# A change to a kernel

A Trainium2 kernel in raw Bass. Each change is traced through the code before it is run; then its result is given, and at the end why.

## The inputs

From the reference program:

~~~python
D_MODEL = 1024
BATCH = 1
SEQ = 256
DEPTH = 1
DEC_BATCH = 8
DEC_SEQ = 4
PAST_LEN = 1024
PAGE_SIZE = 128
CONV_CH = D_MODEL // 2
CONV_K = 3
N_HEADS = 8
N_KV_HEADS = 2
GROUP = N_HEADS // N_KV_HEADS
HEAD_DIM = 64
CMP_STRIDE = 16
CMP_LEN = 2 * CMP_STRIDE
CMP_HIDDEN = 2 * HEAD_DIM
SEL_BLOCK = 64
SEL_TOPN = 16
WINDOW = 512
BAND_BLOCK = 128
Q_BLOCK = 128
ROPE_THETA = 10000.0
PEER_HEADS = 8
PEER_NKEYS = 128
PEER_EXPERTS = PEER_NKEYS * PEER_NKEYS
PEER_QDIM = 256
PEER_HALF = PEER_QDIM // 2
PEER_TOPK = 16
PEER_BLOCK = 128
RMS_EPS = 1e-6
NEG = -1e30
FORCE_BONUS = 1e4
Q_W = N_HEADS * HEAD_DIM
KV_W = N_KV_HEADS * HEAD_DIM
IN_SIZES = (CONV_CH, CONV_CH, CONV_CH, Q_W, KV_W, KV_W, KV_W, KV_W, KV_W, KV_W, 3 * N_HEADS, 2 * D_MODEL)
IN_WIDTH = sum(IN_SIZES)
kernel_name = 'hybrid_shortconv_nsa_peer_step'
~~~

The reference program's inputs, by name, type and shape:

~~~text
x_prompt: float32 [1, 256, 1024]
x_sample: float32 [8, 4, 1024]
cache_cmp_k: float32 [1, 80, 128, 2, 64]
cache_cmp_v: float32 [1, 80, 128, 2, 64]
cache_slc_k: float32 [1, 80, 128, 2, 64]
cache_slc_v: float32 [1, 80, 128, 2, 64]
cache_win_k: float32 [1, 8, 512, 2, 64]
cache_win_v: float32 [1, 8, 512, 2, 64]
state_conv: float32 [1, 8, 2, 512]
page_table: int32 [8, 8]
norm_mix: float32 [1, 1024]
w_in: float32 [1, 1024, 4888]
conv_w: float32 [1, 3, 512]
cmp_pos_k: float32 [1, 32, 64]
cmp_w1_k: float32 [1, 32, 64, 128]
cmp_b1_k: float32 [1, 128]
cmp_w2_k: float32 [1, 128, 64]
cmp_pos_v: float32 [1, 32, 64]
cmp_w1_v: float32 [1, 32, 64, 128]
cmp_b1_v: float32 [1, 128]
cmp_w2_v: float32 [1, 128, 64]
q_norm: float32 [1, 64]
k_norm_cmp: float32 [1, 64]
k_norm_slc: float32 [1, 64]
k_norm_win: float32 [1, 64]
w_out_conv: float32 [1, 512, 1024]
w_out_nsa: float32 [1, 512, 1024]
w_o: float32 [1, 1024, 1024]
norm_ffn: float32 [1, 1024]
peer_wq: float32 [1, 1024, 2048]
peer_sub_keys: float32 [1, 8, 2, 128, 128]
peer_u: float32 [1, 16384, 1024]
peer_v: float32 [1, 16384, 1024]
~~~

## The kernel

This version passes the check below. Parts that the changes do not touch are left out, as marked.

~~~python
from contextlib import ExitStack
import numpy as np
import concourse.bass as bass
from concourse import mybir
D = 1024
SEQ = 256
NB = 8
NQ = 4
PAST = 1024
PAGE = 128
NPOOL = 80
NH, NG, R = 8, 2, 4
# ... lines 13 to 17 left out
PH, PK, PTOP = 8, 128, 16
EPS = 1e-6
NEG = -1e30
P = 128
NS = NB * NQ
NT = SEQ + NS
KC = D // P
TILES = [(0, P), (P, P), (2 * P, NS)]
QKV = 12 * HD + 4 * NG * HD + 3 * NH
PIECES = [(0, 512), (512, 512), (1024, QKV - 1024)]
PAGES = PAST // PAGE
SETB = 4
# ... lines 30 to 37 stand in the diff
I32 = mybir.dt.int32
U32 = mybir.dt.uint32
# ... lines 40 to 43 left out
W_TOK, W_CONV, W_MG, W_YC, W_YN, W_O, W_Q, W_U, W_V, W_END = 0, 12, 24, 40, 44, 48, 56, 72, 200, 328
def columns(parts):
    at, out = 0, {}
# ... lines 47 to 56 left out
AR, USED = columns([("a", 10752), ("b", 6984), ("qnT", 1024), ("qrT", 1024), ("qbn", 256), ("qbr", 256), ("ksT", NT),
                    ("kwT", NT), ("z", 4 * NT), ("oT", 4 * NT), ("up", 4 * 258), ("us", 4 * NB * 6), ("vnew", 768),
                    ("kcT", 4 * P + 16), ("vc", 9 * P), ("sec", 256), ("hid", 256), ("kcn", 5 * P),
                    ("vset", 6144), ("kring", 1536), ("xcp", 512), ("rr", 2 * NT)])
# ... lines 61 to 76 stand in the diff
            return ctx.enter_context(nc.sbuf_tensor(name, shape, dt))
        def sem(name):
            return ctx.enter_context(nc.semaphore(name))
        ps = ctx.enter_context(nc.psum_tensor("ps", [P, 8, 512], F32))
        aux = sb("aux", [P, AUX])
# ... lines 82 to 92 stand in the diff
        rg = aux[:, STATS + 96 + 9 * NH:STATS + 102 + 9 * NH]
        bias = aux[:, STATS + 102 + 9 * NH:STATS + 104 + 9 * NH]
        def C(name, n=P):
            a, b = CONST[name]
            return cst[0:n, a:b]
        def M(name):
            a, b = SMALL[name]
            return sml[:, a:b]
        def ar(name, lo=0, n=None):
            a, b = AR[name]
            return arena[:, a + lo:(b if n is None else a + lo + n)]
        def rt(name):
            a, b = RT[name]
            return arena[:, UP0 + a:UP0 + b]
        def over(x, axis, n):
            y = x.unsqueeze(axis)
            shape = list(y.shape)
            shape[axis] = n
            return y.broadcast_to(shape)
# ... lines 112 to 118 stand in the diff
        tmpq = ar("b", 3 * QKV + 1536, 768)
        xsq = ar("b", 0, KC * NT).rearrange("p (k n) -> p k n", k=KC)
        xsq2 = ar("vset", 0, KC * NT).rearrange("p (k n) -> p k n", k=KC)
# ... lines 122 to 131 left out
        qbn = ar("qbn").rearrange("p (b m) -> p b m", b=NB)
        qbr = ar("qbr").rearrange("p (b m) -> p b m", b=NB)
# ... lines 134 to 136 left out
        up = ar("up").rearrange("p (k n) -> p k n", k=4)
# ... lines 138 to 141 left out
        sec, hid = ar("sec"), ar("hid")
# ... lines 143 to 147 left out
        S = Sems()
        ring_in = [sem(f"ring_in{i}") for i in range(RING)]
        def link_on(eng, s):
            count = [0]
            def link(ins):
                count[0] += 1
                ins.then_inc(s, 1)
                eng.wait_ge(s, count[0])
# ... lines 156 to 158 left out
        def load_chunks(eng, i):
# ... lines 160 to 162 left out
            for j in range(16):
                page = eng.value_load(ptab[0:1, 16 * t + j:16 * t + j + 1], min_val=0, max_val=NPOOL - 1)
                eng.dma_start(xc[:, i % 3, j, :, :, :].rearrange("p k g c -> p (k g c)"),
                              A["cache_cmp_" + "kv"[v]][bass.ds(page, 1)].rearrange("o p c -> (o p) c")).then_inc(S[f"xc_in{i % 6}"], 16)
        def load_keys(eng, b, h):
# ... lines 168 to 174 left out
            if h == 2:
                eng.dma_start(kplaces[b % 4][2], A["cache_win_kT"][b]).then_inc(S[f"k_in{b % 4}_2"], 16)
                return
            for p in range(4):
                at = b * PAGES + 4 * h + p
# ... lines 180 to 191 stand in the diff
        @block.sync
        def _(sp):
# ... lines 194 to 202 stand in the diff
                    sp.dma_start(ring[:, i % RING, 0:2 * w], A[f"wtok{i // 4}"][i % 4]).then_inc(ring_in[i % RING], 16)
                    return
                src = A["wT"][i - W_CONV] if i < W_YC else A["wout"][i - W_YC]
                sp.dma_start(ring[:, i % RING, :], src).then_inc(ring_in[i % RING], 16)
            for i in range(W_CONV):
                load(i)
                if i == RING - 1:
                    sp.dma_start(ar("a", 0, 4096), A["w1"]).then_inc(S["w1_in"], 16)
                    sp.wait_ge(S["ptab_in"], 16)
# ... lines 212 to 215 left out
            for i in range(W_CONV, W_U):
# ... lines 217 to 228 left out
                if i == W_YN - 1:
                    sp.dma_start(xT[:, :, :], A["xT"]).then_inc(S["x_again"], 16)
                    for b in range(4, NB):
                        load_keys(sp, b, 1)
# ... lines 233 to 258 stand in the diff
                for b4 in range(SETB):
                    b = SETB * s + b4
                    for p in range(PAGES):
                        page = pool.value_load(ptab[0:1, b * PAGES + p:b * PAGES + p + 1], min_val=0, max_val=NPOOL - 1)
                        pool.dma_start(vset[s][:, (b4 * 8 + p) * P:(b4 * 8 + p + 1) * P],
                                       A["cache_slc_v"][bass.ds(page, 1)].rearrange("o p c -> (o p) c")).then_inc(S[f"v_in{s}"], 16)
                    pool.dma_start(vset[s][:, 4096 + b4 * 512:4096 + (b4 + 1) * 512].rearrange("p (t c) -> p t c", t=4),
                                   A["cache_win_v"][b].rearrange("(t p) c -> p t c", p=P)).then_inc(S[f"v_in{s}"], 16)
# ... lines 267 to 274 left out
            pool.wait_ge(S["comp_mm"], 10)
            load_values(1)
# ... lines 277 to 292 stand in the diff
            act.dma_start(sml[:, :], A["smalls"]).then_inc(S["smalls_in"], 16)
            for i in range(4):
                act.wait_ge(S[f"x_in{i}"], 16)
                act.activation(xsq[:, 2 * i:2 * i + 2, :], xT[:, 2 * i:2 * i + 2, :], ACT.Square).then_inc(S["x_squared"], 1)
            act.wait_ge(S["x_var"], 1)
            act.activation(rr[:, 1, :], rr[:, 0, :], ACT.Sqrt).then_inc(S["x_std"], 1)
            act.wait_ge(S["ptab_in"], 16)
            load_chunks(act, 2)
            for p, (c0, w) in enumerate(PIECES):
                act.wait_ge(S["slots_used"], 4 * (p + 1))
                for t, (n0, n) in enumerate(TILES):
                    act.activation(ptok[0:n, t, c0:c0 + w], ps[0:n, 3 * (p % 2) + t, 0:w], ACT.Copy).then_inc(S["tok_copied"], 1)
# ... lines 305 to 309 left out
            for t, (n0, n) in enumerate(TILES):
# ... lines 311 to 319 left out
                for v, src in enumerate([qr[0:n, 640:768], ptok[0:n, t, C_VS + P:C_VS + 2 * P]]):
                    done = S[["k_rows_out", "rows_out"][v]]
                    if t < 2:
                        act.dma_start(O[["kw", "vw"][v]][n0:n0 + n, :], src).then_inc(done, 16)
# ... lines 324 to 326 left out
                if t < 2:
                    act.activation(qnT[:, :, n0:n0 + n], ps[:, 0, :].rearrange("p (r n) -> p r n", r=R), ACT.Copy)
                    act.activation(qrT[:, :, n0:n0 + n], ps[:, 1, :].rearrange("p (r n) -> p r n", r=R), ACT.Copy)
                    for v in range(2):
                        for g in range(NG):
                            for s2 in range(2):
                                act.activation(xcp[64 * s2:64 * s2 + 64, v, :, g, 8 * t:8 * t + 8],
# ... lines 334 to 340 stand in the diff
                                act.activation(
                                    q[64 * g:64 * g + 64, :, 16 * g:16 * g + 16].rearrange("p b (q r) -> p b q r", r=R)[:, :, :, r],
                                    ps[64 * g:64 * g + 64, i, r * P:r * P + NS].rearrange("p (b q) -> p b q", b=NB), ACT.Copy)
                act.activation(ksT[:, n0:n0 + n], ps[:, 2, 0:n], ACT.Copy)
                act.activation(kwT[:, n0:n0 + n], ps[:, 2, P:P + n], ACT.Copy).then_inc(S["qT_copied"], 1)
            copy_cc(3)
            for t, (n0, n) in enumerate(TILES):
                act.activation(sg[0:n, t, :], ptok[0:n, t, C_NG:C_NG + 24], ACT.Exp, scale=-1.0).then_inc(S["gate_exp"], 1)
            act.wait_ge(S["u_ready"], 4)
            cstate = O["cstate"].rearrange("p (k n) -> p k n", k=4)
            act.dma_start(cstate[:, :, 0:2], up[:, :, 256:258]).then_inc(S["conv_out"], 16)
# ... lines 352 to 412 left out
            def copy_weights(s):
                act.wait_ge(S["sp_turned"], s + 1)
                act.activation(pT[:, 0:1024], ps[:, 0:2, :].rearrange("p b c -> p (b c)"), ACT.Copy).then_inc(S["spT_act"], 1)
# ... lines 416 to 424 left out
            copy_weights(0)
            sample_exps(1)
# ... lines 427 to 495 stand in the diff
            def mean_square(rr):
                dve.tensor_scalar(rr[:, 0, :], ps[:, 0, 0:NT], 1.0 / D, EPS, ALU.mult, ALU.add).then_inc(S["x_var"], 1)
            def scaled(out, k, gain, rr):
# ... lines 499 to 503 left out
            mean_square(rr)
            dve.wait_ge(S["x_std"], 1)
# ... lines 506 to 512 stand in the diff
                dve.wait_ge(S["tok_copied"], 3 + t + 1)
# ... lines 514 to 519 left out
                dve.tensor_scalar(st[0:n, 0:12], st[0:n, 0:12], 1.0 / HD, EPS, ALU.mult, ALU.add).then_inc(S["qk_var"], 1)
# ... lines 521 to 525 left out
                q3, t3 = heads(qn[0:n, :]), heads(tmpq[0:n, :])
# ... lines 527 to 683 left out
            for m in range(KC):
                y_product(W_YN, m)
                if m:
                    dve.wait_ge(S["merged"], m)
# ... lines 688 to 721 stand in the diff
                        for i in range(groups):
# ... lines 723 to 740 left out
                t3 = tv.rearrange("p (h k) -> p h k", h=PH)
                link(dve.tensor_copy(z8[:, 0:8], t3[:, :, 0]))
                dve.tensor_tensor(t3, t3, over(z8[:, 0:8], 2, PTOP), ALU.subtract).then_inc(S["top_shift"], 1)
# ... lines 744 to 749 left out
                for c in range(2):
                    place = abf[:, c * P:(c + 1) * P].rearrange("p (h k) -> p h k", h=PH)
                    link(dve.tensor_tensor(eq.rearrange("p (k a) -> p k a", a=PTOP), over(abf[:, c * P:(c + 1) * P], 2, PTOP),
# ... lines 753 to 758 stand in the diff
                dve.tensor_tensor(gi[:, 0:P].rearrange("p (h k) -> p h k", h=PH), t3, over(z8[:, 8:16], 2, PTOP), ALU.mult).then_inc(S["routed"], 1)
            dve.wait_ge(S["route_turned"], 1)
            last = dve.tensor_copy(aux[:, LISTS:HOT].rearrange("p (i n) -> p i n", i=3), ps[:, 5:8, 0:NT])
# ... lines 762 to 846 stand in the diff
                slot_ready(pe, i)
                for k in range(n):
                    last = pe.matmul(ps[:, bank, 0:NT], ring[:, i % RING, at + k * P:at + (k + 1) * P], rhs[:, k, :],
                                     start=(k == 0), stop=(k == n - 1))
                return last
# ... lines 852 to 958 left out
            for u in range(4):
                qt, g = u // 2, u % 2
                nk = P * (qt + 1)
                lane, n0 = slice(64 * g, 64 * g + 64), qt * P
# ... lines 963 to 1002 left out
            def score(s):
# ... lines 1004 to 1006 left out
                for b4 in range(SETB):
                    b = SETB * s + b4
                    rows = slice(32 * b4, 32 * b4 + 32)
# ... lines 1010 to 1074 left out
            pe.wait_ge(S["yc_used"], KC)
            for m in range(KC):
# ... lines 1077 to 1079 left out
                last.then_inc(S["slots_used" if m % 2 else "y_even"], 1)
            pe.wait_ge(S["merged"], KC)
            for m in range(KC):
                if m >= 2:
                    pe.wait_ge(S["x1_ready"], m - 1)
                project(W_O + m, 2 + m % 2, mg).then_inc(S["slots_used"], 1)
# ... lines 1086 to 1114 stand in the diff
                if t == 2:
                    pe.wait_ge(S["pk_copied"], 1)
                for i in range(16):
# ... lines 1118 to 1178 stand in the diff
    def put(name, x):
        a, b = CONST[name]
# ... lines 1181 to 1186 left out
    for t, (n0, n) in enumerate(TILES):
# ... lines 1188 to 1190 left out
    put("iota", np.tile(np.arange(P, dtype=f), (P, 1)))
# ... lines 1192 to 1220 left out
def kernel(x_prompt, x_sample, cache_cmp_k, cache_cmp_v, cache_slc_k, cache_slc_v, cache_win_k, cache_win_v, state_conv,
# ... lines 1222 to 1229 left out
    cut = np.cumsum([0, 512, 512, 512, 512, P, P, P, P, P, P, 24, 2048])
    cb, cc, ch, q, kc, vc, ks, vs, kw, vw, ng, mg = (w[:, cut[i]:cut[i + 1]] for i in range(12))
    q = q.reshape(D, NG, R, HD).transpose(0, 2, 1, 3).reshape(D, 512)
    tok = np.concatenate([q, ks, kw, kc, vc, vs, vw, ng], 1)
# ... lines 1234 to 1268 left out
    arrays, A, O = {}, {}, {}
    for name, v in feed.items():
        v = np.ascontiguousarray(v)
        arrays["in_" + name] = v
        A[name] = nc.dram_tensor("in_" + name, v.shape, mybir.dt.from_np(v.dtype), kind="ExternalInput").ap()
    shapes = {"yT": (P, KC, NT), "kc": (NT, P), "vc": (NT, P), "ks": (NT, P), "vs": (NT, P), "kw": (SEQ, P), "vw": (SEQ, P),
              "wk": (NB, WINDOW, P), "wv": (NB, WINDOW, P), "cstate": (P, 4 * 18)}
    for name, shape in shapes.items():
        O[name] = nc.dram_tensor("out_" + name, shape, F32, kind="ExternalOutput").ap()
# ... lines 1278 to 1289 left out
~~~

## The check

Each version is built for the chip and then run in the instruction-level simulator with its race detector on. The run must end, and the outputs must be finite and agree with the reference within bounds. A version can fail by a data race, a semaphore race, a deadlock, NaN or inf, wrong values, a read of memory that it has not written, or a refusal by the build. The simulator fills memory that was never written with NaN and refuses most reads of bytes that still belong to an earlier tile. The race detector takes semaphore waits and drains, with what follows from them, as order. Queue order serves between TensorE's matmuls and transposes, except in the row-tile case below; on another engine it does not order a compute instruction's write after an earlier compute instruction's read, whatever the distance. It also counts as data races, when nothing orders them, two engines on one PSUM bank and 32-partition quadrant, reads included; two matmuls from different row tiles of one tiling mode into one bank and quadrant; and two Pool instructions in which different Q7 cores both read or both write the same 16 partitions, the cores being counted from each operand's start partition. A wait on an engine's compute instruction covers its earlier compute instructions. Most reads of SBUF or PSUM bytes last written under another tensor's name are refused, padding included.

## Change 1, to the kernel above

~~~diff
--- before.py
+++ after.py
@@ -30,8 +30,10 @@
 SCALE = HD ** -0.5
 RING = 4
 HALF = PK // 2
-GT = 9
-VBANK = (4, 5, 6, 7)
+GRP = 4
+GROUPS = NT // GRP
+EXP_AT, TURN_AT, ROUTE_AT = 46, 49, 51
+VBANK = ((4, 5, 6, 7), (0, 1, 2, 3))
 F32 = mybir.dt.float32
 F32R = mybir.dt.float32r
 BF16 = mybir.dt.bfloat16
@@ -61,16 +63,21 @@
 assert USED <= ARENA, (USED, ARENA)
 UP0 = HALF * NT
 RT, USED = columns([("qq", 16 * NT), ("sub", 2048), ("sp", 3 * 2048), ("lv", 256), ("li", 256), ("lf", 256),
-                    ("tv", 128), ("ti", 128), ("ab", 256), ("abf", 256), ("gi", 9 * P), ("z8", 16), ("rr", 2 * NT)])
+                    ("tv", 3 * 128), ("ti", 128), ("ab", 256), ("abf", 256), ("gi", 9 * P), ("z8", 48), ("rr", 2 * NT)])
 RT["cand"], RT["eq"] = (0, 2048), (2048, 4096)
 assert USED <= HALF * NT, USED
 STATS = NCONST + NSMALL
 LISTS, HOT = P, P + 3 * NT
-AUX = max(STATS + 96 + 9 * NH + 8, HOT + GT * (P + HALF))
+AUX = max(STATS + 96 + 9 * NH + 8, HOT + 2 * GRP * 2 * P)
 UNITS = [(t, v) for v in range(2) for t in range(5)]
 PAGED = [u for u, (t, v) in enumerate(UNITS) if t < 4]
-def staged(i):
-    return 2 * (i - W_Q)
+def w_group(j):
+    return j - ROUTE_AT
+def weighed_before(j):
+    return min(max(w_group(j) + 1, 0), GROUPS) * GRP
+def v_tile(t):
+    pp, dh = t // 2, t % 2
+    return pp // 32 * 64 + dh * 32 + pp % 32
 def program(nc, A, O):
     with ExitStack() as ctx:
         def sb(name, shape, dt=F32):
@@ -82,11 +89,16 @@
         cst, sml = aux[:, 0:NCONST], aux[:, NCONST:STATS]
         ring = sb("ring", [P, RING, 1024])
         xT = sb("xT", [P, KC, NT])
-        mov_hi, mov_lo = sb("mov_hi", [P, KC, NT], F32R), sb("mov_lo", [P, KC, NT], F32R)
-        w_hi, w_lo = sb("w_hi", [P, 2, 512], F32R), sb("w_lo", [P, 2, 512], F32R)
+        with nc.sbuf_tensor("v_even", [P, 3200], F32):
+            with nc.sbuf_tensor("h2", [P, KC, NT], F32) as h2, nc.sbuf_tensor("gap", [P, 320], F32), \
+                    nc.sbuf_tensor("act_low", [P, 2, NT], F32) as act_low:
+                pass
+        w_hi, w_lo, mov_hi, mov_lo = [None] * 2, [None] * 2, [None] * 2, [None] * 2
+        for i in range(2):
+            w_hi[i], w_lo[i] = sb(f"w_hi{i}", [P, 1024], F32R), sb(f"w_lo{i}", [P, 1024], F32R)
+            mov_hi[i], mov_lo[i] = sb(f"mov_hi{i}", [P, 2 * NT], F32R), sb(f"mov_lo{i}", [P, 2 * NT], F32R)
         ptab = sb("ptab", [1, 64], I32)
-        oh = aux[:, HOT:HOT + GT * (P + HALF)].rearrange("p (x c) -> p x c", x=GT)
-        zero16 = sb("zero16", [P, NT], BF16)
+        oh = aux[:, HOT:HOT + 2 * GRP * 2 * P].rearrange("p (i x c) -> p i x c", i=2, x=GRP)
         arena = sb("arena", [P, ARENA])
         st = aux[:, STATS:STATS + 96]
         sg = aux[:, STATS + 96:STATS + 96 + 9 * NH].rearrange("p (t c) -> p t c", t=3)
@@ -112,7 +124,8 @@
         ident = C("ident")
         rr = ar("rr").rearrange("p (i n) -> p i n", i=2)
         rr2 = rt("rr").rearrange("p (i n) -> p i n", i=2)
-        h2 = arena[:, 0:KC * NT].rearrange("p (k n) -> p k n", k=KC)
+        hg = arena[:, 0:KC * NT].rearrange("p (k n) -> p k n", k=KC)
+        rows = arena[:, :].rearrange("p (j n) -> p j n", n=NT)
         ptok = ar("b", 0, 3 * QKV).rearrange("p (t c) -> p t c", t=3)
         qn = ar("b", 3 * QKV, 768)
         qr = ar("b", 3 * QKV + 768, 768)
@@ -180,12 +193,6 @@
                 page = eng.value_load(ptab[0:1, at:at + 1], min_val=0, max_val=NPOOL - 1)
                 eng.dma_start(kplaces[b % 4][h][:, p * P:(p + 1) * P], A["cache_slc_k"][bass.ds(page, 1)].rearrange("o p c -> (o p) c"))\
                     .then_inc(S[f"k_in{b % 4}_{h}"], 16)
-        hot_first = mov_hi[:, 4:8, :].rearrange("p k n -> p (k n)").rearrange("p (x c) -> p x c", x=GT)
-        hot_second = mov_lo[:, 4:8, :].rearrange("p k n -> p (k n)").rearrange("p (x c) -> p x c", x=GT)
-        hot_eq = aux[:, HOT:HOT + GT * HALF].rearrange("p (x c) -> p x c", x=GT)
-        hot_sum = aux[:, HOT + GT * HALF:HOT + 2 * GT * HALF].rearrange("p (x c) -> p x c", x=GT)
-        route_parts = ps[:, 1:4, :].rearrange("p b c -> p (b c)")[:, 0:GT * P].rearrange("p (n j) -> p n j", n=GT)
-        gT_low = aux[:, HOT + 2 * GT * HALF:HOT + 2 * GT * HALF + NT]
         block = ctx.enter_context(nc.Block())
         def slot_ready(eng, i):
             eng.wait_ge(ring_in[i % RING], 16 * (i // RING + 1))
@@ -194,9 +201,7 @@
             for i in range(4):
                 sp.dma_start(xT[:, 2 * i:2 * i + 2, :], A["xT"][:, 2 * i:2 * i + 2, :]).then_inc(S[f"x_in{i}"], 16)
             def load(i):
-                if i >= W_Q + RING:
-                    sp.wait_ge(S["lo_ready"], 2 + staged(i - RING + 1))
-                elif i >= RING:
+                if i >= RING:
                     sp.wait_ge(S["slots_used"], i - RING + 1)
                 if i < W_CONV:
                     w = PIECES[i // 4][1]
@@ -233,26 +238,25 @@
                         load_keys(sp, b, 2)
                 if i == W_Q - 1:
                     sp.dma_start(rt("sub"), A["sub"]).then_inc(S["sub_in"], 16)
-            with sp.Fori(0, PK // RING) as it:
-                for s in range(RING):
-                    sp.wait_ge(S["lo_ready"], it * (2 * RING) + (2 + staged(W_U - RING + s + 1)))
-                    sp.dma_start(ring[:, s, :], A["uT"][bass.ds(it * RING + s, 1)].rearrange("o p c -> (o p) c")).then_inc(ring_in[s], 16)
-            with sp.Fori(0, PK // RING) as it:
-                for s in range(RING):
-                    sp.wait_ge(S["lo_ready"], it * (2 * RING) + (2 + staged(W_V - RING + s + 1)))
-                    sp.dma_start(ring[:, s, :], A["v"][bass.ds(it * RING + s, 1)].rearrange("o p c -> (o p) c")).then_inc(ring_in[s], 16)
+            for j in range(PK):
+                sp.wait_ge(S["slots_used"], W_U + j - RING + 1)
+                sp.dma_start(ring[:, j % RING, :], A["uT"][j]).then_inc(ring_in[j % RING], 16)
+            for t in range(PK):
+                if t < RING:
+                    sp.wait_ge(S["slots_used"], W_V + t - RING + 1)
+                else:
+                    sp.wait_ge(S["w_low"], t - RING + 1)
+                sp.dma_start(ring[:, t % RING, :], A["v"][v_tile(t)]).then_inc(ring_in[t % RING], 16)
             for q in range(2):
-                sp.wait_ge(S["y_ready"], 3 + q)
+                sp.wait_ge(S["y_ready"], 4 * (q + 1))
                 sp.dma_start(O["yT"][:, 4 * q:4 * q + 4, :], xT[:, 4 * q:4 * q + 4, :]).then_inc(S["y_out"], 16)
             sp.wait_ge(S["y_out"], 32)
         @block.gpsimd
         def _(pool):
-            pool.memset(ar("qbn"), 0.0).then_inc(S["u_free"], 2)
-            pool.memset(ar("qbr"), 0.0).then_inc(S["hi_used"], 2)
-            pool.memset(up[:, :, 0:2], 0.0).then_inc(S["w_free"], 1)
-            pool.memset(hid[:, 0:128], 0.0).then_inc(S["lo_used"], 2)
-            pool.memset(hid[:, 128:256], 0.0).then_inc(S["lo_ready"], 2)
-            pool.memset(zero16[:, :], 0.0).then_inc(S["zeroed"], 1)
+            pool.memset(ar("qbn"), 0.0).then_inc(S["zeroed"], 1)
+            pool.memset(ar("qbr"), 0.0).then_inc(S["zeroed"], 1)
+            pool.memset(up[:, :, 0:2], 0.0).then_inc(S["zeroed"], 1)
+            pool.memset(hid[:, :], 0.0).then_inc(S["zeroed"], 1)
             pool.dma_start(ptab[:, :], A["pages"]).then_inc(S["ptab_in"], 16)
             pool.wait_ge(S["ptab_in"], 16)
             def load_values(s):
@@ -277,16 +281,6 @@
             for b in (2, 1, 3, 4, 5, 6, 7):
                 load_keys(pool, b, 0)
             pool.wait_ge(S["win_kept"], 32)
-            def split_low(s, n, it=None, step=0):
-                at = lambda c: c if it is None else it * step + c
-                for h in range(2):
-                    pool.wait_ge(S["hi_ready"], at(n + h + 1))
-                    pool.wait_ge(S["lo_used"], at(n + h + 1))
-                    pool.tensor_tensor(w_lo[:, h, :], ring[:, s, h * 512:(h + 1) * 512], w_hi[:, h, :].bitcast(F32), ALU.subtract)\
-                        .then_inc(S["lo_ready"], 1)
-            with pool.Fori(0, (W_END - W_Q) // RING) as it:
-                for s in range(RING):
-                    split_low(s, 2 * s, it, 2 * RING)
         @block.scalar
         def _(act):
             act.dma_start(cst[:, :], A["consts"]).then_inc(S["consts_in"], 16)
@@ -334,7 +328,7 @@
                                                ps[64 * g:64 * g + 64, 2, 256 + v * P:256 + (v + 1) * P]
                                                .rearrange("p (c k s) -> p s k c", k=8, s=2)[:, s2, :, :], ACT.Copy)
                 else:
-                    act.wait_ge(S["zeroed"], 1)
+                    act.wait_ge(S["zeroed"], 4)
                     for i, q in enumerate((qbn, qbr)):
                         for g in range(NG):
                             for r in range(R):
@@ -427,69 +421,61 @@
             copy_heads(0)
             copy_weights(1)
             copy_heads(1)
-            def high_tokens(k, again=0):
-                act.wait_ge(S["h2_in"], 4 * again + k // 2 + 1)
-                act.activation(mov_hi[:, k:k + 2, :], h2[:, k:k + 2, :], ACT.Copy).then_inc(S["h2_high"], 1)
             for k in range(KC):
                 act.wait_ge(S["x1_ready"], k + 1)
                 act.activation(xsq2[:, k, :], xT[:, k, :], ACT.Square).then_inc(S["x_squared"], 1)
-                if k % 2:
-                    high_tokens(k - 1)
             act.wait_ge(S["x_var"], 2)
             act.activation(rr2[:, 1, :], rr2[:, 0, :], ACT.Sqrt).then_inc(S["x_std"], 1)
-            def split_high(i, it=None):
-                n = staged(i)
-                at = lambda c, step: c if it is None else it * step + c
-                act.wait_ge(ring_in[i % RING], at(16 * (i // RING + 1), 16))
-                for h in range(2):
-                    act.wait_ge(S["hi_used"], at(n + h + 1, 2 * RING))
-                    act.wait_ge(S["lo_ready"], at(n + h + 1, 2 * RING))
-                    act.activation(w_hi[:, h, :], ring[:, i % RING, h * 512:(h + 1) * 512], ACT.Copy).then_inc(S["hi_ready"], 1)
-            for i in range(W_Q, W_U):
-                split_high(i)
-            act.wait_ge(S["lo_used"], 2 + staged(W_U))
-            for k in range(0, KC, 2):
-                high_tokens(k, 1)
-            split_high(W_U)
             for t, (n0, n) in enumerate(TILES):
                 act.wait_ge(S["pk_mm"], t + 1)
                 b0 = 4 * ((t + 1) % 2)
                 act.activation(rt("sp")[0:n, t * 2048:(t + 1) * 2048], ps[0:n, b0:b0 + 4, :].rearrange("p b c -> p (b c)"), ACT.Copy)\
                     .then_inc(S["pk_copied"], 1)
-            def gelus(it, j0, ahead=RING):
-                for s in range(RING):
-                    if s < ahead:
-                        split_high(W_U + j0 + s + 1, it)
-                    act.wait_ge(S["lo_used"], it * (2 * RING) + (2 + staged(W_U + j0 + s + 1)))
-                    act.activation(arena[:, bass.ds((it * RING + (j0 + s)) * NT, NT)], ps[:, s % 2, 0:NT], ACT.Gelu).then_inc(S["u_free"], 1)
-            for t, (n0, n) in enumerate(TILES):
-                with act.Fori(0, 4) as it:
-                    gelus(it, 16 * t)
-                act.wait_ge(S["top_shift"], t + 1)
-                act.activation(rt("tv")[0:n, :], rt("tv")[0:n, :], ACT.Exp).then_inc(S["top_exp"], 1)
-            with act.Fori(0, 4) as it:
-                gelus(it, 48)
-            act.wait_ge(S["route_copied"], 1)
-            with act.Fori(0, HALF // RING - 1) as it:
-                gelus(it, HALF)
-            with act.Fori(0, 1) as it:
-                gelus(it, PK - RING, RING - 1)
-            act.wait_ge(S["w_free"], 1 + 32)
-            for q in range(4):
-                if q == 2:
-                    act.wait_ge(S["w_free"], 1 + 64)
-                with act.Fori(0, 8) as it:
-                    for s in range(RING):
-                        act.wait_ge(S["lo_used"], it * (2 * RING) + (2 + staged(W_V + 32 * q + s - 1)))
-                        act.activation(mov_hi[:, 2 * (s % 2):2 * (s % 2) + 2, :].rearrange("p j n -> p (j n)"),
-                                       arena[:, bass.ds((it * 8 + (HALF * (q // 2) + 2 * s)) * NT, 2 * NT)], ACT.Copy)\
-                            .then_inc(S["mov_high"], 1)
-                        split_high(W_V + 32 * q + s, it)
-                        if q < 2 and s % 2:
-                            n = 32 + 16 * q + s // 2 + 1
-                            act.wait_ge(S["route_mm"], it * 2 + n)
-                            act.wait_ge(S["w_free"], it * 2 + n)
-                            act.activation(hot_sum, route_parts[:, :, HALF:P], ACT.Copy).then_inc(S["low_copied"], 1)
+            def gelu_tile(j):
+                act.wait_ge(S["slots_used"], W_U + j + 1)
+                cut = weighed_before(j)
+                if cut:
+                    if j >= ROUTE_AT + 2:
+                        act.wait_ge(S["tile_weighed"], j - ROUTE_AT - 1)
+                    last = act.activation(act_low[:, j % 2, 0:cut], ps[:, j % 2, 0:cut], ACT.Gelu)
+                if cut < NT:
+                    last = act.activation(rows[:, j, cut:NT], ps[:, j % 2, cut:NT], ACT.Gelu)
+                last.then_inc(S["u_done"], 1)
+            def store_weights(g):
+                j, bank = ROUTE_AT + g, 2 + g % 6
+                act.wait_ge(S["route_mm"], g + 1)
+                act.activation(rows[:, j:PK, GRP * g:GRP * g + GRP], ps[:, bank, :].rearrange("p (x c) -> p c x", x=GRP)[:, j:PK, :], ACT.Copy)\
+                    .then_inc(S["stored"], 1)
+            def mov_high(pp):
+                if pp >= 2:
+                    act.wait_ge(S["lo_used"], 2 * (pp - 2) + 2)
+                    act.wait_ge(S["mov_low"], pp - 1)
+                act.activation(mov_hi[pp % 2][:, :], arena[:, 2 * pp * NT:(2 * pp + 2) * NT], ACT.Copy).then_inc(S["mov_high"], 1)
+            def w_high(t):
+                act.wait_ge(ring_in[t % RING], 16 * ((W_V + t) // RING + 1))
+                if t >= 2:
+                    act.wait_ge(S["hi_used"], t - 1)
+                    act.wait_ge(S["w_low"], t - 1)
+                act.activation(w_hi[t % 2][:, :], ring[:, t % RING, :], ACT.Copy).then_inc(S["w_high"], 1)
+            for j in range(PK):
+                if j == EXP_AT:
+                    act.wait_ge(S["top_shift"], 3)
+                    for t, (n0, n) in enumerate(TILES):
+                        act.activation(rt("tv")[0:n, t * P:(t + 1) * P], rt("tv")[0:n, t * P:(t + 1) * P], ACT.Exp).then_inc(S["top_exp"], 1)
+                if 0 <= w_group(j) < GROUPS:
+                    store_weights(w_group(j))
+                if j == PK - 1:
+                    act.wait_ge(S["direct"], GROUPS)
+                    act.wait_ge(S["tile_weighed"], 2)
+                    mov_high(0)
+                    w_high(0)
+                gelu_tile(j)
+            for t in range(1, PK):
+                if t % 2 == 0:
+                    if t == 2:
+                        act.wait_ge(S["tile_weighed"], PK - ROUTE_AT)
+                    mov_high(t // 2)
+                w_high(t)
         @block.vector
         def _(dve):
             link = link_on(dve, S["dve_order"])
@@ -506,7 +492,7 @@
             link(dve.reciprocal(rr[:, 0, :], rr[:, 1, :]))
             for k in range(KC):
                 scaled(xT, k, M("norm_mix"), rr).then_inc(S["h_ready"], 1)
-            dve.wait_ge(S["zeroed"], 1)
+            dve.wait_ge(S["zeroed"], 4)
             dve.tensor_copy(us[:, :, :, 0:2], M("state").rearrange("p (k b n) -> p k b n", k=4, b=NB))
             heads = lambda x: x.rearrange("p (h d) -> p h d", d=HD)
             def head_rows(t, n):
@@ -688,34 +674,27 @@
                 link(dve.tensor_tensor(mt, ps[:, 4 + m % 2, 0:NT], mg[:, 8 + m, :], ALU.mult))
                 dve.tensor_tensor(mg[:, m, :], mg[:, m, :], mt, ALU.add).then_inc(S["merged"], 1)
             dve.wait_ge(S["x_again"], 16)
-            def low_tokens(k, again=0):
-                dve.wait_ge(S["h2_high"], 4 * again + k // 2 + 1)
-                dve.tensor_tensor(mov_lo[:, k:k + 2, :], h2[:, k:k + 2, :], mov_hi[:, k:k + 2, :].bitcast(F32), ALU.subtract)\
-                    .then_inc(S["h2_split"], 1)
             for m in range(KC):
                 dve.wait_ge(S["slots_used"], W_O + m + 1)
                 dve.tensor_tensor(xT[:, m, :], xT[:, m, :], ps[:, 2 + m % 2, 0:NT], ALU.add).then_inc(S["x1_ready"], 1)
                 dve.wait_ge(S["x1_ready"], m + 1)
-                last = dve.tensor_scalar(h2[:, m, :], xT[:, m, :], M("norm_ffn")[:, m:m + 1], None, ALU.mult)
-                if m % 2:
-                    last.then_inc(S["h2_in"], 1)
-                    low_tokens(m - 1)
+                dve.tensor_scalar(hg[:, m, :], xT[:, m, :], M("norm_ffn")[:, m:m + 1], None, ALU.mult).then_inc(S["hg_ready"], 1)
             dve.wait_ge(S["x_sumsq"], 2)
             mean_square(rr2)
             dve.wait_ge(S["x_std"], 2)
             link(dve.reciprocal(rr2[:, 0, :], rr2[:, 1, :]))
             for i in range(16):
-                dve.wait_ge(S["lo_used"], 2 + staged(W_Q + i + 1))
-                dve.tensor_tensor(rt("qq")[:, i * NT:(i + 1) * NT], ps[:, i % 2, 0:NT], rr2[:, 0, :], ALU.mult).then_inc(S["qq_copied"], 1)
-                if i in (3, 5, 7, 9):
-                    two = h2[:, i - 3:i - 1, :]
-                    dve.tensor_tensor(two, two, over(rr2[:, 0, :], 1, 2), ALU.mult).then_inc(S["h2_in"], 1)
-            for k in range(0, KC, 2):
-                low_tokens(k, 1)
+                dve.wait_ge(S["slots_used"], W_Q + i + 1)
+                dve.tensor_tensor(rt("qq")[:, i * NT:(i + 1) * NT], ps[:, 6 + i % 2, 0:NT], rr2[:, 0, :], ALU.mult).then_inc(S["qq_copied"], 1)
+                if i < KC:
+                    if i == 0:
+                        dve.wait_ge(S["hg_ready"], KC)
+                    dve.tensor_tensor(h2[:, i, :], hg[:, i, :], rr2[:, 0, :], ALU.mult).then_inc(S["h2_ready"], 1)
             for t, (n0, n) in enumerate(TILES):
                 sp, cand, eq = (rt(x)[0:n, :] for x in ("sp", "cand", "eq"))
                 sp = sp[:, t * 2048:(t + 1) * 2048]
                 lv, li, lf, tv, ti, ab, abf, z8 = (rt(x)[0:n, :] for x in ("lv", "li", "lf", "tv", "ti", "ab", "abf", "z8"))
+                tv, z8 = tv[:, t * P:(t + 1) * P], z8[:, 16 * t:16 * t + 16]
                 gi = rt("gi")[0:n, 3 * P * t:3 * P * (t + 1)]
                 def top16(groups, width, src, val, idx):
                     for half in range(2):
@@ -753,6 +732,10 @@
                                            over(C("iota16", n), 1, P), ALU.is_equal))
                     link(dve.tensor_tensor(e4, e4, over(lf4[:, :, c, :], 2, PTOP), ALU.mult))
                     link(dve.tensor_reduce(gi[:, (1 + c) * P:(2 + c) * P], eq.rearrange("p (k a) -> p k a", a=PTOP), AX.X, ALU.add))
+            for t, (n0, n) in enumerate(TILES):
+                tv, z8 = rt("tv")[0:n, t * P:(t + 1) * P], rt("z8")[0:n, 16 * t:16 * t + 16]
+                t3 = tv.rearrange("p (h k) -> p h k", h=PH)
+                gi = rt("gi")[0:n, 3 * P * t:3 * P * (t + 1)]
                 dve.wait_ge(S["top_exp"], t + 1)
                 link(dve.tensor_reduce(z8[:, 0:8], t3, AX.X, ALU.add))
                 link(dve.reciprocal(z8[:, 8:16], z8[:, 0:8]))
@@ -762,85 +745,56 @@
             last.then_inc(S["route_copied"], 1)
             dve.wait_ge(S["route_copied"], 1)
             gT, i1T, i2T = (aux[:, LISTS + i * NT:LISTS + (i + 1) * NT] for i in range(3))
-            def one_hots(it, g):
-                for x in range(GT):
-                    n = it * (2 * GT) + (g * GT + x)
-                    dve.tensor_scalar(oh[:, x, 0:P], C("iota"), i1T[:, bass.ds(n, 1)], None, ALU.is_equal)
-                    last = dve.tensor_scalar(oh[:, x, P:P + HALF], C("iota")[:, 0:HALF],
-                                             i2T[:, bass.ds(n, 1)], gT[:, bass.ds(n, 1)], ALU.is_equal, ALU.mult)
+            def one_hots(g):
+                if g >= 2:
+                    dve.wait_ge(S["route_mm"], g - 1)
+                for x in range(GRP):
+                    n = g * GRP + x
+                    dve.tensor_scalar(oh[:, g % 2, x, 0:P], C("iota"), i1T[:, n:n + 1], None, ALU.is_equal)
+                    last = dve.tensor_scalar(oh[:, g % 2, x, P:2 * P], C("iota"), i2T[:, n:n + 1], gT[:, n:n + 1], ALU.is_equal, ALU.mult)
                 last.then_inc(S["oh_ready"], 1)
-            def weigh(it, g):
-                dve.wait_ge(S["route_mm"], it * 2 + (g + 1))
-                w = arena[:, 0:HALF * NT].rearrange("p (j n) -> p n j", n=NT)[:, bass.ds(it * (2 * GT) + g * GT, GT), :]
-                dve.tensor_tensor(w, ps[:, 2:4, :].rearrange("p b c -> p (b c)")[:, 0:GT * HALF].rearrange("p (n j) -> p n j", n=GT),
-                                  w, ALU.mult).then_inc(S["w_free"], 1)
-            def first_rows(tok):
-                dve.tensor_tensor(hot_first, over(C("iota"), 1, GT), over(i1T[:, bass.ds(tok, GT)], 2, P), ALU.is_equal)
-            def second_places(tok):
-                dve.tensor_tensor(hot_eq, over(C("iota")[:, HALF:P], 1, GT), over(i2T[:, bass.ds(tok, GT)], 2, HALF), ALU.is_equal)\
-                    .then_inc(S["eq_ready"], 1)
-            def second_rows(it, g0):
-                tok = it * (2 * GT) + g0 * GT
-                dve.wait_ge(S["eq_ready"], it * 2 + (g0 + 1))
-                dve.tensor_tensor(hot_second[:, :, 0:HALF], hot_eq, over(gT[:, bass.ds(tok, GT)], 2, HALF), ALU.mult)
-                dve.tensor_tensor(hot_second[:, :, HALF:P], hot_eq, over(gT_low[:, bass.ds(tok, GT)], 2, HALF), ALU.mult)\
-                    .then_inc(S["oh_ready"], 1)
-            def weigh_split(it, g0):
-                dve.wait_ge(S["low_copied"], it * 2 + (g0 + 1))
-                dve.tensor_tensor(hot_sum, route_parts[:, :, 0:HALF], hot_sum, ALU.add).then_inc(S["sum_ready"], 1)
-                dve.wait_ge(S["sum_ready"], it * 2 + (g0 + 1))
-                w = arena[:, HALF * NT:PK * NT].rearrange("p (j n) -> p n j", n=NT)[:, bass.ds(it * (2 * GT) + g0 * GT, GT), :]
-                dve.tensor_tensor(w, hot_sum, w, ALU.mult).then_inc(S["w_free"], 1)
-            def split_moving(it, q, s):
-                dve.wait_ge(S["mov_high"], it * RING + (32 * q + s + 1))
-                two = slice(2 * (s % 2), 2 * (s % 2) + 2)
-                dve.tensor_tensor(mov_lo[:, two, :].rearrange("p j n -> p (j n)"),
-                                  arena[:, bass.ds((it * 8 + (HALF * (q // 2) + 2 * s)) * NT, 2 * NT)],
-                                  mov_hi[:, two, :].rearrange("p j n -> p (j n)").bitcast(F32), ALU.subtract)\
-                    .then_inc(S["mov_ready"], 1)
-            dve.wait_ge(S["u_free"], 2 + HALF)
-            with dve.Fori(0, 16) as it:
-                for g in range(2):
-                    one_hots(it, g)
-                    weigh(it, g)
-            dve.wait_ge(S["u_free"], 2 + PK)
-            link(dve.tensor_copy(hot_first.rearrange("p x c -> p (x c)")[:, 0:NT], gT))
-            link(dve.tensor_tensor(gT_low, gT, hot_first.rearrange("p x c -> p (x c)")[:, 0:NT].bitcast(F32), ALU.subtract))
-            first_rows(0)
-            second_places(0)
-            for q in range(4):
-                if q == 0:
-                    dve.wait_ge(S["w_free"], 1 + 32)
-                if q == 2:
-                    dve.wait_ge(S["w_free"], 1 + 64)
-                if q >= 2:
-                    with dve.Fori(0, 8) as it:
-                        for s in range(RING):
-                            split_moving(it, q, s)
-                else:
-                    split_moving(0, q, 0)
-                    for times, at in ((7, 0), (1, 7)):
-                        with dve.Fori(0, times) as it:
-                            for s in range(0, RING, 2):
-                                g0 = 16 * q + 2 * at + s // 2
-                                tok = it * (2 * GT) + (g0 + 1) * GT
-                                more = g0 < 31
-                                second_rows(it, g0)
-                                split_moving(it, q, RING * at + s + 1)
-                                if more:
-                                    dve.wait_ge(S["oh_ready"], it * 2 + (32 + g0 + 1))
-                                    second_places(tok)
-                                dve.wait_ge(S["route_mm"], it * 2 + (32 + g0 + 1))
-                                if more:
-                                    first_rows(tok)
-                                if RING * at + s + 2 < 32:
-                                    split_moving(it, q, RING * at + s + 2)
-                                weigh_split(it, g0)
-                dve.wait_ge(S["lo_used"], 2 + staged(W_V + 32 * (q + 1)))
+            def weigh_rows(g):
+                j, bank = ROUTE_AT + g, 2 + g % 6
+                dve.wait_ge(S["u_done"], j)
+                dve.wait_ge(S["stored"], g + 1)
+                w = rows[:, 0:j, GRP * g:GRP * g + GRP]
+                dve.tensor_tensor(w, ps[:, bank, :].rearrange("p (x c) -> p c x", x=GRP)[:, 0:j, :], w, ALU.mult).then_inc(S["direct"], 1)
+            def weigh_tile(j):
+                dve.wait_ge(S["u_done"], j + 1)
+                cut = weighed_before(j)
+                dve.tensor_tensor(rows[:, j, 0:cut], act_low[:, j % 2, 0:cut], rows[:, j, 0:cut], ALU.mult).then_inc(S["tile_weighed"], 1)
+            def w_low_part(t):
+                dve.wait_ge(S["w_high"], t + 1)
+                if t >= 2:
+                    dve.wait_ge(S["lo_used"], t - 1)
+                dve.tensor_tensor(w_lo[t % 2][:, :], ring[:, t % RING, :], w_hi[t % 2][:, :].bitcast(F32), ALU.subtract).then_inc(S["w_low"], 1)
+            def mov_low_part(pp):
+                dve.wait_ge(S["mov_high"], pp + 1)
+                if pp >= 2:
+                    dve.wait_ge(S["hi_used"], 2 * (pp - 2) + 2)
+                dve.tensor_tensor(mov_lo[pp % 2][:, :], arena[:, 2 * pp * NT:(2 * pp + 2) * NT], mov_hi[pp % 2][:, :].bitcast(F32), ALU.subtract)\
+                    .then_inc(S["mov_low"], 1)
+            one_hots(0)
+            for j in range(ROUTE_AT, PK):
+                g = w_group(j)
+                if g + 1 < GROUPS:
+                    one_hots(g + 1)
+                if g < GROUPS:
+                    weigh_rows(g)
+                if g:
+                    weigh_tile(j - 1)
+            mov_low_part(0)
+            w_low_part(0)
+            weigh_tile(PK - 1)
+            for t in range(1, PK):
+                if t % 2 == 0:
+                    mov_low_part(t // 2)
+                w_low_part(t)
+            for dh in range(2):
+                dve.wait_ge(S["lo_used"], PK - 1 + dh)
                 for m in range(4):
-                    x = xT[:, 4 * (q % 2) + m, :]
-                    last = dve.tensor_tensor(x, x, ps[:, VBANK[m], 0:NT], ALU.add)
-                last.then_inc(S["y_ready"], 1)
+                    x = xT[:, 4 * dh + m, :]
+                    dve.tensor_tensor(x, x, ps[:, VBANK[dh][m], 0:NT], ALU.add).then_inc(S["y_ready"], 1)
         @block.tensor
         def _(pe):
             def project(i, bank, rhs, n=KC, at=0):
@@ -1086,29 +1040,17 @@
                 if m >= 2:
                     pe.wait_ge(S["x_squared"], 4 + m - 1)
                     square_sum(xsq2, m - 2)
+            for k in range(KC):
+                pe.wait_ge(S["hg_ready"], k + 1)
+            project(W_Q, 6, hg).then_inc(S["slots_used"], 1)
             for k in range(KC - 2, KC):
                 pe.wait_ge(S["x_squared"], 4 + k + 1)
                 last = square_sum(xsq2, k)
             last.then_inc(S["x_sumsq"], 1)
-            def split_project(n, bank, it=None):
-                at = lambda c: c if it is None else it * (2 * RING) + c
-                for h in range(2):
-                    pe.wait_ge(S["hi_ready"], at(n + h + 1))
-                    for mov in (mov_hi, mov_lo):
-                        for k in range(4):
-                            last = pe.matmul(ps[:, bank, 0:NT], w_hi[:, h, k * P:(k + 1) * P], mov[:, 4 * h + k, :],
-                                             start=(h == 0 and k == 0 and mov is mov_hi), stop=False, skip_group_check=True)
-                    last.then_inc(S["hi_used"], 1)
-                    pe.wait_ge(S["lo_ready"], at(2 + n + h + 1))
-                    for k in range(4):
-                        last = pe.matmul(ps[:, bank, 0:NT], w_lo[:, h, k * P:(k + 1) * P], mov_hi[:, 4 * h + k, :],
-                                         start=False, stop=(h == 1 and k == 3), skip_group_check=True)
-                    last.then_inc(S["lo_used"], 1)
-            pe.wait_ge(S["h2_split"], 4)
-            for i in range(16):
+            for i in range(1, 16):
                 if i >= 2:
                     pe.wait_ge(S["qq_copied"], i - 1)
-                split_project(staged(W_Q + i), i % 2)
+                project(W_Q + i, 6 + i % 2, hg).then_inc(S["slots_used"], 1)
             pe.wait_ge(S["qq_copied"], 16)
             pe.wait_ge(S["sub_in"], 16)
             for t, (n0, n) in enumerate(TILES):
@@ -1118,61 +1060,54 @@
                     last = pe.matmul(ps[0:n, 4 * ((t + 1) % 2) + i // 4, (i % 4) * P:(i % 4 + 1) * P], rt("qq")[:, i * NT + n0:i * NT + n0 + n],
                                      rt("sub")[:, i * P:(i + 1) * P], start=True, stop=True)
                 last.then_inc(S["pk_mm"], 1)
-            def expert_tile(it, j0, s):
-                pe.wait_ge(S["u_free"], it * RING + (j0 + s + 1))
-                split_project(staged(W_U + j0 + s), s % 2, it)
-            def routing_split(it, g):
-                pe.wait_ge(S["oh_ready"], it * 2 + (32 + g + 1))
-                pe.wait_ge(S["w_free"], it * 2 + (32 + g + 1))
-                for x in range(GT):
-                    last = pe.matmul(ps[:, 1 + x // 4, x % 4 * P:(x % 4 + 1) * P], hot_first[:, x, :], hot_second[:, x, :], start=True, stop=True)
-                last.then_inc(S["route_mm"], 1)
-            def routing(it, g):
-                pe.wait_ge(S["oh_ready"], it * 2 + (g + 1))
-                pe.wait_ge(S["w_free"], it * 2 + (g + 1))
-                for x in range(GT):
-                    at = x * HALF
-                    last = pe.matmul(ps[:, 2 + at // 512, at % 512:at % 512 + HALF], oh[:, x, 0:P], oh[:, x, P:P + HALF], start=True, stop=True)
+            def turn_routes():
+                pe.wait_ge(S["routed"], 3)
+                for t, (n0, n) in enumerate(TILES):
+                    for i in range(3):
+                        last = pe.transpose(ps[:, 5 + i, n0:n0 + n], rt("gi")[0:n, (3 * t + i) * P:(3 * t + i + 1) * P], ident[0:n, 0:n])
+                last.then_inc(S["route_turned"], 1)
+            def route(g):
+                pe.wait_ge(S["oh_ready"], g + 1)
+                if g >= 6:
+                    pe.wait_ge(S["direct"], g - 5)
+                    pe.wait_ge(S["stored"], g - 5)
+                for x in range(GRP):
+                    last = pe.matmul(ps[:, 2 + g % 6, x * P:(x + 1) * P], oh[:, g % 2, x, 0:P], oh[:, g % 2, x, P:2 * P], start=True, stop=True)
                 last.then_inc(S["route_mm"], 1)
             pe.wait_ge(S["pk_copied"], 2)
-            pe.wait_ge(S["h2_split"], 8)
-            with pe.Fori(0, HALF // RING) as it:
-                for s in range(RING):
-                    expert_tile(it, 0, s)
-            pe.wait_ge(S["routed"], 3)
-            for t, (n0, n) in enumerate(TILES):
-                for i in range(3):
-                    last = pe.transpose(ps[:, 5 + i, n0:n0 + n], rt("gi")[0:n, (3 * t + i) * P:(3 * t + i + 1) * P], ident[0:n, 0:n])
-            last.then_inc(S["route_turned"], 1)
-            with pe.Fori(0, HALF // RING) as it:
-                for s in range(RING):
-                    expert_tile(it, HALF, s)
-                    if s % 2 == 0:
-                        routing(it, s // 2)
-            pe.wait_ge(S["u_free"], 2 + PK)
-            for q in range(4):
-                if q:
-                    pe.wait_ge(S["y_ready"], q)
-                for m in range(4):
-                    pe.matmul(ps[:, VBANK[m], 0:NT], zero16[:, 0:P], zero16[:, :], start=True, stop=False, skip_group_check=True)
-                with pe.Fori(0, 8) as it:
-                    for s in range(RING):
-                        n = staged(W_V + 32 * q + s)
-                        pe.wait_ge(S["mov_ready"], it * RING + (32 * q + s + 1))
-                        for h in range(2):
-                            pe.wait_ge(S["hi_ready"], it * (2 * RING) + (n + h + 1))
-                            for m in range(4):
-                                for mov in (mov_hi, mov_lo):
-                                    last = pe.matmul(ps[:, VBANK[m], 0:NT], w_hi[:, h, m * P:(m + 1) * P], mov[:, 2 * (s % 2) + h, :],
-                                                     start=False, stop=False, skip_group_check=True)
-                            last.then_inc(S["hi_used"], 1)
-                            pe.wait_ge(S["lo_ready"], it * (2 * RING) + (2 + n + h + 1))
-                            for m in range(4):
-                                last = pe.matmul(ps[:, VBANK[m], 0:NT], w_lo[:, h, m * P:(m + 1) * P], mov_hi[:, 2 * (s % 2) + h, :],
-                                                 start=False, stop=False, skip_group_check=True)
-                            last.then_inc(S["lo_used"], 1)
-                        if q < 2 and s % 2 == 0:
-                            routing_split(it, 16 * q + s // 2)
+            pe.wait_ge(S["h2_ready"], KC)
+            for j in range(PK):
+                if j == TURN_AT:
+                    turn_routes()
+                if 0 <= w_group(j) < GROUPS:
+                    route(w_group(j))
+                if j >= 2:
+                    pe.wait_ge(S["u_done"], j - 1)
+                project(W_U + j, j % 2, h2).then_inc(S["slots_used"], 1)
+            def value_tile(t):
+                pp, dh = t // 2, t % 2
+                pe.wait_ge(S["w_high"], t + 1)
+                pe.wait_ge(S["mov_low"], pp + 1)
+                for h in range(2):
+                    for m in range(4):
+                        for mov in (mov_hi, mov_lo):
+                            last = pe.matmul(ps[:, VBANK[dh][m], 0:NT], w_hi[t % 2][:, h * 512 + m * P:h * 512 + (m + 1) * P],
+                                             mov[pp % 2][:, h * NT:(h + 1) * NT],
+                                             start=(pp == 0 and h == 0 and mov is mov_hi), stop=False, skip_group_check=True)
+                last.then_inc(S["hi_used"], 1)
+                pe.wait_ge(S["w_low"], t + 1)
+                for h in range(2):
+                    for m in range(4):
+                        last = pe.matmul(ps[:, VBANK[dh][m], 0:NT], w_lo[t % 2][:, h * 512 + m * P:h * 512 + (m + 1) * P],
+                                         mov_hi[pp % 2][:, h * NT:(h + 1) * NT],
+                                         start=False, stop=(pp == HALF - 1 and h == 1), skip_group_check=True)
+                last.then_inc(S["lo_used"], 1)
+            pe.wait_ge(S["direct"], GROUPS)
+            pe.wait_ge(S["stored"], GROUPS)
+            for t in range(PK):
+                if t == 1:
+                    pe.wait_ge(S["u_done"], PK)
+                value_tile(t)
 def constants():
     f = np.float32
     c = np.zeros((P, NCONST), f)
~~~

### Trace

1. Hunks in order.
- Constants: `GRP = 4`, `GROUPS = 72`, `EXP_AT, TURN_AT, ROUTE_AT = 46, 49, 51`, two `VBANK` sets.
- `RT`: `tv` grows to 384, `z8` to 48; `AUX` uses `HOT + 2048`; new `w_group`, `weighed_before`, `v_tile`.
- Allocation: `v_even`, `h2`, `gap`, `act_low` are opened and released at once; `w_hi0, w_lo0, mov_hi0, mov_lo0, w_hi1, ...` follow; `oh` has two halves; `zero16` goes.
- `hg` takes arena 0:2304; `rows` views the arena; the `hot_*` views go.
- SP: ring loads wait on `slots_used`, value loads on `w_low`; output waits on `y_ready` 4, 8.
- Pool: four memsets raise `zeroed`; `split_low` goes.
- ACT: `gelu_tile`, `store_weights`, `mov_high`, `w_high`.
- DVE: `hg`, `h2`, a split routing loop, `one_hots`, `weigh_rows`, `weigh_tile`, low parts, final add.
- PE: plain `project` into banks 6/7 and 0/1, `route` into banks 2 to 7, `value_tile`.

2. Aliasing, in floats from the released base. `h2`, `gap` and `act_low` are opened while `v_even` is live, so under in-order placement `v_even` is 0:3200, `h2` 3200:5504, `gap` 5504:5824, `act_low` 5824:6400. Set 0 takes 1024+1024+576+576 = 3200. Set 1: `w_hi1` 3200:4224, `w_lo1` 4224:5248, `mov_hi1` 5248:5824, `mov_lo1` 5824:6400. `h2` lies under `w_hi1`, `w_lo1`, `mov_hi1`; `act_low` is `mov_lo1`. The allocator is not printed, and the verdict does not rest on it. The old total was 4608+2048+144 floats, so space shrinks.

3. Are the aliased bytes reused early? `w_high(1)` follows `gelu_tile(127)`, whose `slots_used >= 200` covers the last PE read of `h2`. DVE's `w_low_part(1)` waits `w_high >= 2`, which follows from it. `mov_high(1)` at t = 2 stands behind `act.wait_ge(S["tile_weighed"], PK - ROUTE_AT)`, 77, all reads of `act_low`; `mov_low_part(1)` waits `mov_high >= 2` and inherits that. Each name is written in full before its first read.

4. `slots_used`. After W_O it stands at 56; 16 W_Q projects bring 72; 128 W_U projects bring 200. SP's `W_U + j - RING + 1` is 69 at j = 0, the use of tile 68 in slot 0. Value tile t < 4 waits 197 + t. For t ≥ 4, `w_low >= t - 3` covers both readers of the slot, since `w_low_part` waits `w_high`. `w_high` waits 16·((200+t)//4+1), 816 at t = 0, the 51st load of slot 0. The counts agree.

5. W_Q stage. PE waits `hg_ready` 1 to 8, then project i waits `qq_copied >= i - 1` for bank 6 + i % 2. The DVE `h2` multiply waits `hg_ready >= 8`. `cand` and `eq` sit at `UP0`, clear of `hg`. Gelu 0 writes arena 0:288 over `hg` after project 72, which follows `h2_ready >= 8`. The last earlier users of banks 6 and 7 are in lines left out.

6. Do the `pk` banks collide with the expert projects? t = 0 uses banks 4 to 7, t = 1 banks 0 to 3, t = 2 banks 4 to 7. `pe.wait_ge(S["pk_copied"], 2)` frees banks 0 and 1. Project j waits `u_done >= j - 1`, gelu j − 2 in the same bank.

7. Deadlock around j = 46 to 51? ACT at j = 46 waits `top_shift >= 3`, raised by the first DVE loop, which needs only the `pk` copies. The second loop waits `top_exp`, raises `routed`; PE at j = 49 turns into banks 5 to 7; DVE copies them to `aux`. `route(0)` waits `oh_ready >= 1`, raised after `route_copied`, so banks 5 to 7 are free for g = 3 to 5. No cycle forms.

8. `rows` against the routing area. `UP0 = 64·288`, so rows 64 to 127 overlay `RT`. `store_weights(0)` writes rows 51:128, columns 0:4, after `route_mm >= 1`, which follows `route_copied` and every `RT` reader on DVE and PE. Gelu 64 comes later still.

9. Coverage. At j = 51 + g the cut is 4(g+1). Group g stores weights in rows ≥ 51+g and weighs rows below directly. Gelu of a row j' < 51+g writes columns from 4(j'−50) ≤ 4g, so those columns hold the raw activation. Rows ≥ 51+g take the `act_low` path. The last group, g = 71, is at j = 122; rows 123 to 127 have cut 288. Every element is weighed once.

10. Bank sharing in routing. ACT's `store_weights(g)` reads bank 2 + g % 6; `weigh_rows(g)` waits `stored >= g + 1` before its read. `route(g)` waits `direct` and `stored >= g - 5`, the users at g − 6. `one_hots(g)` waits `route_mm >= g - 1` for its `oh` half.

11. `act_low` reuse. `weigh_tile(51)` is increment 1, tile k gives k − 50. Gelu j waits j − 52, tile j − 2: 1 at j = 53. DVE waits `u_done >= j + 1`, which also covers `store_weights` at that j, earlier on ACT. Is `weigh_tile(j-1)` unordered against `weigh_rows(g)` just before it? The first touches row j−1, columns 0:4g; the second rows 0:j, columns 4g:4g+4. Disjoint.

12. `mov_high(0)` reads rows 0 and 1 whole. They are written by gelu 0 and 1 on ACT and rewritten by every `weigh_rows`; `direct >= 72` orders it, and `weigh_rows` had waited on `u_done`. `mov_low_part(0)` waits `mov_high >= 1` and inherits that. Is there a cycle at j = 127? `direct` reaches 72 at DVE's j = 122, needing `u_done >= 122` and `stored >= 72`. DVE's `mov_low_part(0)` precedes `weigh_tile(127)`, and ACT issues `mov_high(0)` and `w_high(0)` before gelu 127. `w_high(0)` needs value tile 0, loaded after `slots_used >= 197`. All are reachable.

13. Value stage. t = 0 writes banks 4 to 7 after `direct` and `stored >= 72`; t = 1 writes banks 0 to 3 after `u_done >= 128`. One group per bank, `start` on its first matmul. `w_high(t)` waits `hi_used` and `w_low >= t - 1`; `w_low_part(t)` waits `lo_used >= t - 1`. `mov_high(2)` waits `lo_used >= 2` (tiles 0, 1) and `mov_low >= 1`; `mov_low_part(2)` waits `hi_used >= 2`. The final adds wait `lo_used` 127 (tile 126) and 128.

14. Tile order. The old tile 32q + i had output half q % 2 and pair 32(q//2) + i. `v_tile` gives pp//32·64 + dh·32 + pp % 32, so q = 2(pp//32) + dh. t = 127 gives 127. It matches.

15. `zeroed`. Four Pool memsets add 1 each and both waiters take the full 4; `hid` is cleared as one tile. The pre-charged `u_free`, `hi_used`, `w_free`, `lo_used`, `lo_ready` offsets are gone from every printed wait.

16. Weighing. No printed access lacks an order and no count disagrees. The riskiest new access is the write of `mov_lo1` over `act_low`, closed by `act.wait_ge(S["tile_weighed"], PK - ROUTE_AT)`. Remaining risk lies in use of released handles and in banks 6/7 under lines left out. The forecast is a pass.

Verdict before the run: it passes the check (chance of passing: 66 in 100).

### Result

The version passed the check. It also gave the right result on a Trainium2 chip.

## Why change 1 passed

A near version failed with a data race:

~~~text
PsumBankConflict: PSUM bank conflict (core 0): Activation READ(ps) and the earlier DVE READ(ps) both use PSUM bank 2, partitions 0-31, and nothing orders them: the earlier instruction is DVE instruction #720 and engine Activation is only synchronized with DVE instructions through #711.
Prior Instruction I-7049 : DVE TensorTensor wait:S[route_mm]>=1 out=[dt.float32@arena_set:[[36864, 128], [288, 51], [1, 4]]] in=[dt.float32@ps_set+1024:[[4096, 128], [1, 51], [128, 4]], dt.float32@arena_set:[[36864, 128], [288, 51], [1, 4]]] op=AluOpType.mult  update:S[direct]++1
[cut]
~~~

From that version to this one:

~~~diff
--- before.py
+++ after.py
@@ -757,5 +757,5 @@
                 j, bank = ROUTE_AT + g, 2 + g % 6
                 dve.wait_ge(S["u_done"], j)
-                dve.wait_ge(S["route_mm"], g + 1)
+                dve.wait_ge(S["stored"], g + 1)
                 w = rows[:, 0:j, GRP * g:GRP * g + GRP]
                 dve.tensor_tensor(w, ps[:, bank, :].rearrange("p (x c) -> p c x", x=GRP)[:, 0:j, :], w, ALU.mult).then_inc(S["direct"], 1)
~~~

The tightest place is the routing bank `2 + g % 6`, which has two readers. ScalarE's `store_weights(g)` copies columns `j:PK` of each token's block, and VectorE's `weigh_rows(g)` reads columns `0:j`. The bytes are disjoint, but the bank and the quadrants are shared. The check counts two engines on one bank and quadrant as a race, reads included. The Trainium skill, page "PSUM — Partial Sum Buffer", agrees: a ScalarE read against a VectorE read collides even on disjoint columns, and colliding readers mostly get wrong data.

The line that keeps it right is `dve.wait_ge(S["stored"], g + 1)`. ScalarE raises `stored` on the copy, which itself waits `route_mm >= g + 1`. That one wait therefore orders matmul, ScalarE read and VectorE read.

The near version waited `S["route_mm"], g + 1` on VectorE, so both readers were released by the same matmul. The remaining `u_done >= j` covers ScalarE only through gelu j − 1, which precedes `store_weights(g)`.

The message fits g = 0. I-7049 waits `route_mm>=1`, reads `ps_set+1024` (bank 2 = 2·512), covers 51 rows (`ROUTE_AT`) by 4 columns, and raises `direct`. The ScalarE instruction is cut from the message. It is `store_weights(0)`: the next ScalarE read of bank 2, `store_weights(6)`, stands behind `route(6)`, which waits `direct >= 1`. The near version on a chip: not run.

The trace in hindsight. Step 10 decided it, quoting the `stored >= g + 1` wait, though step 16 ranked `mov_lo1` over `act_low` as riskier.

Step 3 is false in "Each name is written in full before its first read". At `weigh_tile(51)`'s read of `act_low[:, 1, 0:cut]`, only 4 of that half's 288 columns are written, and the read keeps to them. Step 9's start column 4(j'−50) holds only from j' = 50, since `weighed_before` is 0 for earlier rows; its conclusion stands.

Steps 2, 3 and 16 rested on a guessed allocator placement. Step 5 (banks 6 and 7) and step 7 ("needs only the `pk` copies") rested on left-out lines. The pass settles the doubts about released handles and banks 6 and 7 for this build.

To carry over. When a change has ScalarE and VectorE read different columns of one PSUM bank and quadrant, check that something orders one reader after the other, for example a wait on the other reader's semaphore or on that of a later compute instruction of its engine, directly or through another engine's wait on it; both waiting only on the producing matmul leaves them unordered.
